# A change to a kernel

A Trainium2 kernel in raw Bass. Each change is traced through the code before it is run; then its result is given, and at the end why.

## The inputs

From the reference program:

~~~python
D_MODEL = 1024
BATCH = 1
SEQ = 256
DEPTH = 2
CHUNK = 64
Q_BLOCK = 128
HEAD_DIM = 64
ATTN_HEADS = D_MODEL // 128
CONV_GROUPS = D_MODEL // 256
HGRN_HEADS = D_MODEL // 256
CONV_WIDTH = 3
ATTN_W = ATTN_HEADS * HEAD_DIM
CONV_C = CONV_GROUPS * HEAD_DIM
HGRN_W = HGRN_HEADS * HEAD_DIM
D_MIX = ATTN_W + CONV_C + HGRN_W
IN_SIZES = (ATTN_W, ATTN_W, ATTN_W, ATTN_HEADS,
            CONV_C, CONV_C, CONV_C,
            HGRN_W, HGRN_W, HGRN_W, HGRN_W)
D_IN = sum(IN_SIZES)
IN_SPLITS = [int(v) for v in np.cumsum(IN_SIZES)[:-1]]
D_FF = (7 * D_MODEL) // 2
N_EXPERTS = 8
TOP_K = 2
N_DENSE = (DEPTH + 1) // 2
N_MOE = DEPTH // 2
EPS = 1e-6
FORGET_BIAS_MEAN = 3.0
MASK_VALUE = -1e30
MASK_LOG_DECAY = -1e4
TINY = 1e-30
GRID_W = 64
A_HEADS = 8
A_KV_HEADS = 2
A_GROUP = A_HEADS // A_KV_HEADS
A_HEAD_DIM = 64
AXIAL_THETA = 10000.0
B_HEADS = 8
B_QK_DIM = 32
B_V_DIM = 2 * B_QK_DIM
B_ROT_DIM = B_QK_DIM // 4
ROPE_THETA = 500000.0
C_HEADS = 8
C_Q_RANK = 384
def setup_inputs(seed=0):
    out = dict(first_inputs(seed))
    for name, value in second_inputs(seed + 1).items():
        if name != "x":
            out[name + "_2"] = value
    return out
def setup_inputs(seed=0):
    import zlib
    import numpy as np
    out = dict(_drawn_inputs(seed))
    spreads = {}
    factors = {'hgrn_lb_logits': 6.948,
     'moe_router_b': 4.407,
     'ln1_g_2': 6.103,
     'a_q_norm_2': 8.0,
     'a_k_norm_2': 8.0,
     'b_lambda_2': 5.302,
     'b_subln_2': 8.0,
     'c_q_norm_2': 8.0,
     'c_kv_norm_2': 8.0,
     'ln2_g_2': 3.248,
     'final_g_2': 2.739}
    for name, (base, spread) in spreads.items():
        noise = np.random.default_rng([zlib.crc32(name.encode()), seed]).standard_normal(out[name].shape)
        drawn = base * np.exp(spread * noise) if base else spread * noise
        out[name] = __import__('jax').numpy.asarray(drawn.astype(out[name].dtype))
    for name, factor in factors.items():
        out[name] = (out[name] * factor).astype(out[name].dtype)
    return out
~~~

## The kernel

This version passes the check below. Parts that the changes do not touch are left out, as marked.

~~~python
import itertools
from contextlib import ExitStack
import numpy as np
import concourse.bass as bass
from concourse import mybir
F32 = mybir.dt.float32
F32R = mybir.dt.float32r
ACT = mybir.ActivationFunctionType
ALU = mybir.AluOpType
AX = mybir.AxisListType.X
P = 128
S = 256
NT = S // P
D = 1024
DK = D // P
DEPTH = 2
HD = 64
NH = 8
SLOT = [0, 2, 1, 3]
# ... lines 20 to 28 left out
LEVELS = 8
# ... lines 30 to 37 left out
QW = NOPE + ROT
# ... lines 39 to 60 left out
TABLES1 = ("tri", "cmask", "bsum", "lmask", "onehot", "lbw")
TABLES2 = ("cosA", "sinA", "rotA", "cosB", "sinB", "rotB", "cosC", "sinC", "rotC", "selC", "selCT")
class Count:
    def __init__(self):
        self.n = 0
    def next(self, k=1):
        self.n += k
        return self.n
class Counts:
    def __init__(self):
        self.of = {}
    def next(self, sem, k=1):
        return self.of.setdefault(sem.name, Count()).next(k)
    def now(self, sem):
        return self.of.setdefault(sem.name, Count()).n
class Heads:
    def __init__(self, pair, value, place, dst, keys=S, bias=None, decay=None, less=None):
        self.pair, self.value, self.place, self.dst = pair, value, place, dst
        self.keys, self.bias, self.decay, self.less = keys, bias, decay, less
class Projection:
    def __init__(self, dst, tokens=False, scale=1.0, func=ACT.Copy, then=None, layer=None, wide=None):
        self.dst, self.tokens, self.scale, self.func = dst, tokens, scale, func
        self.then, self.layer, self.wide = then, layer, wide
def build(nc, io):
    ctx = ExitStack()
    with ctx:
        def sem(name):
            return ctx.enter_context(nc.semaphore(name))
        x_loaded, small_loaded, tables_loaded, stored = (
# ... lines 90 to 102 stand in the diff
                             "hn_applied"))
        scored, biased, max_ready, exped, probs_ready, turned, pt_ready, mixed, mixed_out = (
            sem(n) for n in ("scored", "biased", "max_ready", "exped", "probs_ready", "turned", "pt_ready",
# ... lines 106 to 139 left out
        top = (nc.sbuf_base + 63) // 64 * 64
        def at(name, shape, offset, dtype=F32):
            return nc.alloc_sbuf_tensor_at(name, shape, dtype, offset=offset)
# ... lines 143 to 147 left out
        class Region:
            def __init__(self, start):
                self.top = start
            def put(self, name, shape, dtype=F32):
                t = at(name, shape, self.top, dtype)
                self.top += rows(shape)
                return t
        base = Region(top)
# ... lines 156 to 158 left out
        xT = base.put("xT", [P, DK, S])
        slow_raw = at("slow_raw", [P, UNIT], base.top)
        hT = base.put("hT", [P, DK, S])
        at_hhi = base.top
        hhi = base.put("hhi", [P, DK, S], F32R)
        at_hlo = base.top
        hlo = base.put("hlo", [P, DK, S], F32R)
# ... lines 166 to 176 stand in the diff
        selw = base.put("selw", [P, DK, 16])
        stat = base.put("stat", [P, PB, 8])
        overflow = base.put("overflow", [1, 1], mybir.dt.int32)
        arena = base.top
        PS = ctx.enter_context(nc.psum_tensor("PS", [P, 8, 512], F32))
        def banks(b, n):
            return PS[:, b:b + n, :].rearrange("p b c -> p (b c)")
        def pair(t, i):
            return t[:, 2 * i:2 * i + 2, :].rearrange("p t s -> p (t s)")
        def flat(t):
            return t[:].rearrange("p t s -> p (t s)")
        c1 = Region(arena)
        tri = c1.put("tri", [P, NT, S])
        iota = c1.put("iota", [P, P])
        at_moe = c1.top
# ... lines 192 to 198 stand in the diff
        rgs = c1.put("rgs", [P, 2, S])
        rw = Region(c1.top)
        cx = rw.put("cx", [P, 2, S])
# ... lines 202 to 207 left out
        rd = Region(rw.top)
        rk = rd.put("rk", [P, 2, S])
        rkt = rd.put("rkt", [P, NT, S])
# ... lines 211 to 222 stand in the diff
        rh = Region(rd.top)
        qe = rh.put("qe", [P, 2, LEVELS, P])
        ke = rh.put("ke", [P, 2, LEVELS, P])
        kx = rh.put("kx", [P, 2, P])
        assert rh.top <= rd.top + (PB + 2) * rows([P, 4, S])
# ... lines 228 to 251 left out
        r = Region(at_places)
        ohi = r.put("ohi", [P, D], F32R)
        olo = r.put("olo", [P, D], F32R)
        rows_hi_T = at("rows_hi_T", [P, NT, D], at_hhi, F32R)
        rows_lo_T = at("rows_lo_T", [P, NT, D], at_hlo, F32R)
        slots = small[:, 384:400]
# ... lines 258 to 268 stand in the diff
        r = Region(soft)
        chi = r.put("chi", [P, 5, S], F32R)
        clo = r.put("clo", [P, 5, S], F32R)
        r = Region(soft)
        y2hi = r.put("y2hi", [P, 12, S], F32R)
        y2lo = r.put("y2lo", [P, 12, S], F32R)
        r = Region(rp.top)
# ... lines 276 to 312 left out
        def fox_heads(l):
            jobs = []
            for t in range(NT):
                for c in range(2):
                    def head(i, c=c):
                        return 4 * c + SLOT[i]
                    def operands(i, t=t, head=head):
                        h = head(i)
                        lo = HD * (h % 2)
                        return (qkT[lo:lo + HD, h // 2, t * P:(t + 1) * P],
# ... lines 323 to 329 stand in the diff
                        dst=yT[:, 2 * c:2 * c + 2, t * P:(t + 1) * P]))
            return jobs
        def axial_heads():
            jobs = []
            for t in range(NT):
                for c in range(2):
                    def operands(i, t=t, c=c):
                        h, lo = 4 * (i // 2) + 2 * c + i % 2, HD * (i // 2)
                        return qa[lo:lo + HD, h % 4, t * P:(t + 1) * P], qa[lo:lo + HD, 4, :]
                    jobs.append(Heads(operands,
                                      value=lambda i, b: va[:, b, i // 2 * HD:(i // 2 + 1) * HD],
                                      place=lambda i: (HD * (i % 2), i // 2),
                                      dst=y2[:, c:4:2, t * P:(t + 1) * P]))
            return jobs
        def four_heads(t, c, operands, value, y_tiles, less=None):
            return Heads(lambda i: operands(4 * c + SLOT[i], t),
                         value=value and (lambda i, b: value(4 * c + SLOT[i], b)),
                         place=lambda i: (HD * (SLOT[i] % 2), SLOT[i] // 2),
                         dst=y2[:, y_tiles + 2 * c:y_tiles + 2 * c + 2, t * P:(t + 1) * P], less=less)
        def diff_heads():
            jobs = []
            for t in range(NT):
                for c in range(2):
                    for part in range(2):
                        def operands(h, t, part=part):
                            lo = HD * (h % 2) + 32 * part
# ... lines 356 to 371 left out
        def sync_program(sp):
            def load(s):
                if s >= RAW:
                    sp.wait_ge(lo_ready, s - RAW + 1)
                if U_FIRST <= s < U_SECOND:
                    src = io["wm"][MOE_ORDER[s - U_FIRST]]
                else:
                    src = io["ws"][s if s < U_FIRST else s - U_MOE]
                sp.dma_start(raw[s % RAW][:], src).then_inc(raw_landed[s % RAW], 16)
            sp.dma_start(xT[:], io["xT"]).then_inc(x_loaded, 16)
# ... lines 382 to 390 stand in the diff
            sp.wait_ge(expert_added, 4 * NE)
            flag = sp.value_load(overflow[0:1, 0:1], min_val=0, max_val=1)
            with sp.If(flag > 0):
                for r in range(1, ROUNDS):
                    with sp.Fori(0, NE) as e:
                        for i in range(PER_G * GE):
                            n = (r - 1) * U_MOE + i
                            sp.wait_ge(over_used, e * (PER_G * GE) + (n + 1))
                            sp.dma_start(slow_raw[:], io["wm"][bass.ds(e * (PER_G * GE) + i, 1), :, :].rearrange(
                                "a p n -> p (a n)")).then_inc(over_landed, 16)
                sp.wait_ge(over_added, 4 * NE * (ROUNDS - 1))
            for name in TABLES2:
                sp.dma_start(tables[name][:], io[name]).then_inc(tables_loaded, 16)
            for s in range(U_SECOND + RAW, U_ALL):
                load(s)
            for j in range(DK // 2):
                sp.wait_ge(h_scaled, 4 * 8 + j + 1)
                sp.dma_start(io["out"][:, 2 * j:2 * j + 2, :], hT[:, 2 * j:2 * j + 2, :]).then_inc(stored, 16)
            sp.wait_ge(stored, 16 * (DK // 2))
        def scalar_program(act):
# ... lines 411 to 413 left out
            def after(sem, k=1):
                act.wait_ge(sem, C.next(sem, k))
            def step(ins):
                ins.then_inc(act_chain, 1)
                act.wait_ge(act_chain, C.next(act_chain))
            def split_hi(s):
# ... lines 420 to 422 left out
                act.activation(whi[s % SPLIT][:], raw[s % RAW][:], ACT.Copy).then_inc(hi_ready, 1)
# ... lines 424 to 428 left out
            def norm(i, split=True):
                for j in range(DK // 2):
# ... lines 431 to 434 left out
                    act.activation(hT[:, 2 * j:2 * j + 2, :], xT[:, 2 * j:2 * j + 2, :], ACT.Square).then_inc(squared, 1)
                after(summed)
                act.activation(rstd, PS[:, SUMS, 0:S], ACT.Sqrt, bias=epsc[:], scale=1.0 / D).then_inc(rooted, 1)
                for j in range(DK // 2):
                    C.next(h_scaled)
                    if split:
                        act.wait_ge(h_scaled, C.now(h_scaled))
                        act.activation(hhi[:, 2 * j:2 * j + 2, :], hT[:, 2 * j:2 * j + 2, :], ACT.Copy).then_inc(h_hi, 1)
            def out_of(bank, dst, scale=1.0, func=ACT.Copy, wide=None):
                act.wait_ge(unit_used, take())
                src = PS[:, bank, :] if wide is None else PS[:, bank, :].rearrange("p (t c) -> p t c", t=wide)
                act.activation(dst, src, func, scale=scale).then_inc(drained, 1)
                C.next(drained)
# ... lines 448 to 453 left out
            def head_root(bank, rows_, scale):
                after(hn_summed)
                act.activation(rs[0:rows_, :], PS[0:rows_, bank, 0:S], ACT.Sqrt, bias=epsc[0:rows_, :],
                               scale=scale).then_inc(hn_rooted, 1)
            def head_norm(src, nt, rows_, scale, sq):
                head_square(src, sq)
                fill()
                head_root(SUMS, rows_, scale)
                fill()
            def attention(jobs, pbs, pts, fill_every=1):
# ... lines 464 to 466 left out
                for n in range(len(jobs) + 2):
                    if n < len(jobs):
                        j, pb, b, w = jobs[n], pbs[n % PB], 2 * (n % 2), jobs[n].keys
                        sp = PS[:, b:b + 2, :].rearrange("p b (h k) -> p b h k", h=2)
                        m, z = stat[:, n % PB, 0:4], stat[:, n % PB, 4:8]
                        if n >= PB:
                            act.wait_ge(turned, turned_before + turns[n - PB + (jobs[n - PB].value is None)])
# ... lines 474 to 479 left out
                    if n >= 2 and jobs[n - 2].value:
                        after(mixed)
                        act.activation(jobs[n - 2].dst, PS[:, 6, 0:2 * P].rearrange("p (t q) -> p t q", t=2),
                                       ACT.Copy).then_inc(mixed_out, 1)
# ... lines 484 to 486 left out
                    if 1 <= n <= len(jobs) and jobs[n - 1].value:
# ... lines 488 to 492 left out
                        act.activation(pts[k % 2][:, :, 0:kb, :], tp[:, :, 0:kb, :], ACT.Copy).then_inc(pt_ready, 1)
                        k += 1
            def first_mixer(l):
                out_of(6, flat(zf))
                act.wait_ge(drained, C.now(drained))
                act.activation(flat(lf), flat(zf), ACT.Sigmoid).then_inc(z_sigmoid, 1)
                act.activation(flat(rkt), flat(zf), ACT.Sigmoid, scale=-1.0).then_inc(z_sigmoid, 1)
                if l == 0:
                    after(lb_shifted)
                    act.activation(lbw[:], lbw[:], ACT.Exp).then_inc(lb_exped, 1)
# ... lines 503 to 505 left out
                step(act.activation(e, a, ACT.Exp, scale=-1.0))
                act.activation(a, e, ACT.Ln, bias=1.0).then_inc(softplus_done, 1)
                after(f_clipped)
                act.activation(lf[:], lf[:], ACT.Ln).then_inc(f_logged, 1)
                act.activation(lf2[:], lf2[:], ACT.Ln).then_inc(f_logged, 1)
                out_of(7, flat(rq), func=ACT.Silu)
                out_of(6, flat(ri))
# ... lines 513 to 519 stand in the diff
                cum_exp()
                out_of(6, pair(qkT, 1))
                out_of(7, pair(qkT, 2))
                out_of(6, pair(qkT, 3))
                act.wait_ge(drained, C.now(drained))
                head_square(qkT[:], hT[:])
# ... lines 526 to 532 left out
                act.activation(aX.rearrange("p (b s) -> p b s", b=2), PS[:, 0:2, 0:2 * P], ACT.Copy).then_inc(cross_taken, 1)
                out_of(6, flat(cb))
                after(hgrn_done)
                act.activation(pair(yT, 3), PS[:, 5, :], ACT.Copy).then_inc(hgrn_taken, 1)
# ... lines 537 to 540 left out
                act.wait_ge(mixed_out, C.now(mixed_out))
                after(conv_ready)
                head_norm(yT[:], DK, 16, 1.0 / HD, hT[:])
                for j in range(DK // 2):
# ... lines 545 to 547 left out
                    act.activation(yhi[:, 2 * j:2 * j + 2, :], yT[:, 2 * j:2 * j + 2, :], ACT.Copy).then_inc(y_hi, 1)
# ... lines 549 to 553 left out
            def swiglu():
                def up(g):
# ... lines 556 to 560 left out
                    act.activation(ahi[i][:], sil[i][:].rearrange("p (t s) -> p t s", t=2), ACT.Copy).then_inc(ff_hi, 1)
# ... lines 562 to 566 left out
            def routed(r):
                for i in range(16):
                    es, k, b = slice(4 * (i // DK), 4 * (i // DK) + 4), i % DK, i % 4 * 2
                    after(gathered)
                    act.activation(xghi[:, es, k, :], PS[:, b, :].rearrange("p (e s) -> p e s", e=4),
                                   ACT.Copy).then_inc(taken_act, 1)
                after(places_turned)
                act.activation(pm[:].rearrange("p e s -> p (e s)"), banks(0, 4), ACT.Copy).then_inc(places_taken, 1)
# ... lines 575 to 617 left out
            def second_mixer(l):
# ... lines 619 to 652 left out
                for i in range(2):
                    act.wait_ge(unit_used, take())
                    act.activation(qc[0:QW, 4 * i:4 * i + 4, :],
                                   banks(4 + 2 * i, 2).rearrange("p (h s) -> p h s", s=S)[0:QW, :, :], ACT.Copy,
                                   scale=QW ** -0.5).then_inc(drained, 1)
# ... lines 658 to 704 left out
            act.activation(rows_hi_T[:].rearrange("p t d -> p (t d)"), banks(0, 4), ACT.Copy).then_inc(rows_hi, 1)
# ... lines 706 to 720 left out
        def vector_program(dve):
# ... lines 722 to 724 left out
            def after(sem, k=1):
                dve.wait_ge(sem, C.next(sem, k))
            def step(ins):
                ins.then_inc(dve_chain, 1)
                dve.wait_ge(dve_chain, C.next(dve_chain))
            def split_lo(s):
                dve.wait_ge(hi_ready, s + 1)
                dve.tensor_tensor(wlo[s % SPLIT][:], raw[s % RAW][:], whi[s % SPLIT][:].bitcast(F32),
                                  ALU.subtract).then_inc(lo_ready, 1)
# ... lines 734 to 738 left out
            def norm(i, split=True):
# ... lines 740 to 742 left out
                for j in range(DK // 2 + 1):
# ... lines 744 to 748 left out
                    if j and split:
                        ts = slice(2 * j - 2, 2 * j)
                        after(h_hi)
                        dve.tensor_tensor(hlo[:, ts, :], hT[:, ts, :], hhi[:, ts, :].bitcast(F32),
                                          ALU.subtract).then_inc(h_ready, 1)
            def drain():
                take()
                C.next(drained)
            def fill(n=1):
                for _ in range(min(n, len(fillers))):
                    f = fillers.pop(0)
                    drain()
                    if f.then == "conv":
# ... lines 762 to 768 stand in the diff
                    after(hn_spread)
                    for t in range(t0, min(t0 + 2, nt)):
                        ins = dve.scalar_tensor_tensor(
                            out=dst[:, t, :], in0=dst[:, t, :], scalar=gain(t),
                            in1=PS[:, b, (t - t0) * S:(t - t0 + 1) * S], op0=ALU.mult, op1=ALU.mult)
                    ins.then_inc(hn_applied, 1)
                    C.next(hn_applied)
            def head_norm(dst, nt, rows_, gain, banks4):
                fill()
                head_inverse(rows_)
                fill()
                head_apply(dst, nt, gain, banks4)
            def rope(buf, nt, n, which, tmp):
# ... lines 782 to 787 left out
                dve.tensor_tensor(tmp, out[0:n, 0:nt, :], wide(sin), ALU.mult).then_inc(rope_taken, 1)
# ... lines 789 to 792 left out
            def attention(jobs, pbs, fill_every=1):
# ... lines 794 to 796 left out
                for n in range(len(jobs) + 2):
                    if n < len(jobs):
                        j, pb, b, w = jobs[n], pbs[n % PB], 2 * (n % 2), jobs[n].keys
                        sp = PS[:, b:b + 2, :].rearrange("p b (h k) -> p b h k", h=2)
                        m, z = stat[:, n % PB, 0:4], stat[:, n % PB, 4:8]
                        after(scored)
                        if j.bias:
                            if n >= PB:
                                dve.wait_ge(turned, turned_before + turns[n - PB])
                            for i in range(4):
                                col, mask = j.bias(i)
# ... lines 808 to 817 left out
                    if n < len(jobs):
# ... lines 819 to 829 left out
                        if j.value is None:
                            dve.wait_ge(probs_ready, C.now(probs_ready))
            def lower_bounds():
# ... lines 833 to 836 left out
                dve.tensor_tensor(b, b, m, ALU.subtract).then_inc(lb_shifted, 1)
# ... lines 838 to 846 left out
            def short_conv(l):
                w = vec1(l, "conv").rearrange("p (t j) -> p t j", t=2)
                dve.wait_ge(drained, C.now(drained))
# ... lines 850 to 856 left out
                dve.tensor_tensor(pair(yT, 2), flat(cb), flat(cy), ALU.mult).then_inc(conv_ready, 1)
            def levels(t, vs):
                for v in vs:
# ... lines 860 to 863 left out
                    dve.tensor_tensor(dst.rearrange("p (b g s) -> p b g s", b=2, g=2),
                                      PS[:, b:b + 2, 0:2 * P].rearrange("p b (g s) -> p b g s", g=2), mask,
                                      ALU.mult).then_inc(level_masked, 1)
# ... lines 867 to 870 left out
            def decayed(t):
# ... lines 872 to 877 left out
                C.next(decayed_ready)
            def first_mixer(l):
                drain()
                z, a, e = (ft[:, i, :].rearrange("p (t h) -> p t h", t=NT) for i in range(3))
                fb = vec1(l, "fbias").unsqueeze(1).to_broadcast([P, NT, NH])
                after(flogit_done)
                dve.tensor_tensor(z, PS[:, 5, 0:NT * NH].rearrange("p (t h) -> p t h", t=NT), fb,
# ... lines 885 to 890 stand in the diff
                after(z_sigmoid, 2)
                step(dve.tensor_tensor(lf[:], lf[:], om, ALU.mult))
                step(dve.tensor_tensor(lf[:], lf[:], lb, ALU.add))
                dve.tensor_tensor(rkt[:], rkt[:], om, ALU.mult)
                step(dve.tensor_scalar(lf2[:], lf[:], TINY, 1.0 / LN_CUT, ALU.max, ALU.mult))
                dve.tensor_scalar(lf2[:], lf2[:], 1.0, None, ALU.min)
                dve.tensor_scalar(lf[:], lf[:], LN_CUT, None, ALU.max).then_inc(f_clipped, 1)
                after(softplus_done)
                dve.scalar_tensor_tensor(out=lsf[:], in0=z, scalar=0.0, in1=a, op0=ALU.min,
                                         op1=ALU.subtract).then_inc(lsf_ready, 1)
                after(f_logged, 2)
# ... lines 902 to 907 stand in the diff
                after(rk_ready)
                decayed(0)
# ... lines 910 to 914 left out
                dve.wait_ge(decayed_ready, C.now(decayed_ready))
# ... lines 916 to 921 left out
                head_apply(qkT, 8, lambda t: qs1[:] if t < 4 else vec1(l, "kg"), [4, 5])
                levels(1, (2, 3, 4))
# ... lines 924 to 930 stand in the diff
                g = vec1(l, "mix_gain")
                head_norm(yT, DK, 16, lambda t: g[:, t:t + 1], [4, 5])
                dve.wait_ge(hn_applied, C.now(hn_applied))
                dve.tensor_tensor(pair(yT, 3), pair(yT, 3), flat(rgs), ALU.mult).then_inc(y_gated, 1)
                for j in range(DK // 2):
                    ts = slice(2 * j, 2 * j + 2)
                    after(y_hi)
                    dve.tensor_tensor(ylo[:, ts, :], yT[:, ts, :], yhi[:, ts, :].bitcast(F32),
                                      ALU.subtract).then_inc(y_split, 1)
# ... lines 940 to 947 left out
            def swiglu():
                def up(g):
# ... lines 950 to 954 left out
                    dve.tensor_tensor(sil[i][:], sil[i][:], PS[:, 5 + 2 * i, :], ALU.mult).then_inc(act_mult, 1)
                    after(ff_hi)
                    dve.tensor_tensor(alo[i][:], sil[i][:].rearrange("p (t s) -> p t s", t=2),
                                      ahi[i][:].bitcast(F32), ALU.subtract).then_inc(ff_ready, 1)
# ... lines 959 to 965 left out
            def router():
# ... lines 967 to 979 left out
                dve.tensor_tensor(ex, lg, m.unsqueeze(2).to_broadcast([P, NT, NE]), ALU.subtract).then_inc(logits_less, 1)
# ... lines 981 to 994 left out
                dve.tensor_tensor(ex, ex, m.unsqueeze(2).to_broadcast([P, NT, NE]), ALU.mult).then_inc(gates_ready, 1)
# ... lines 996 to 1089 left out
            def second_mixer(l):
# ... lines 1091 to 1120 left out
                C.next(drained, 4)
                rope(qc[0:QW, :, :], NH, QW, "C", hT[0:QW, :, :])
                attention(latent_heads(), pb2)
                for n in range(3):
                    after(y_hi)
                    dve.tensor_tensor(y2lo[:, 4 * n:4 * n + 4, :], y2[:, 4 * n:4 * n + 4, :],
                                      y2hi[:, 4 * n:4 * n + 4, :].bitcast(F32), ALU.subtract).then_inc(y_split, 1)
                for jj in range(2):
                    for n in range(3):
# ... lines 1130 to 1132 left out
                        for i in range(2):
                            dst = pair(mg, 2 * jj + i)
                            dve.tensor_tensor(dst if n == 0 else gs[i][:], pair(sg, 4 * n + 2 * jj + i),
                                              PS[:, b + i, :], ALU.mult).then_inc(gated, 1)
# ... lines 1137 to 1144 left out
                    for i in range(2):
                        after(merged_hi)
                        ts = slice(4 * jj + 2 * i, 4 * jj + 2 * i + 2)
                        dve.tensor_tensor(mlo[:, ts, :], mg[:, ts, :], mhi[:, ts, :].bitcast(F32),
                                          ALU.subtract).then_inc(merged_ready, 1)
                project_to_x()
            def relu_ffn():
                def up(g):
# ... lines 1153 to 1155 left out
                    dve.tensor_tensor(rl[i][:], rl[i][:], rl[i][:], ALU.mult).then_inc(relu_squared, 1)
                    after(ff_hi)
                    dve.tensor_tensor(blo[i][:], rl[i][:].rearrange("p (t s) -> p t s", t=2),
                                      bhi[i][:].bitcast(F32), ALU.subtract).then_inc(ff_ready, 1)
# ... lines 1160 to 1166 left out
            dve.memset(ones[:], 1.0).then_inc(consts_set, 1)
            dve.memset(epsc[:], EPS).then_inc(consts_set, 1)
# ... lines 1169 to 1184 left out
                for r in range(1, ROUNDS):
                    over_round(r)
            for l in range(DEPTH):
# ... lines 1188 to 1193 stand in the diff
            norm(8, split=False)
        def tensor_program(pe):
# ... lines 1196 to 1200 left out
            def after(sem, k=1):
                pe.wait_ge(sem, C.next(sem, k))
            def empty(b, n, sem):
                emptied[b:b + n] = [(sem, C.next(sem))] * n
            def claim(b, n=1):
                for sem, value in dict.fromkeys(x for x in emptied[b:b + n] if x):
                    pe.wait_ge(sem, value)
                emptied[b:b + n] = [None] * n
            def mm(out, a, b, start, stop):
                return pe.matmul(out, a, b, start=start, stop=stop, skip_group_check=True)
# ... lines 1211 to 1221 left out
            def split_in_pairs(sem):
                for j in range(DK // 2):
                    coming[2 * j] = (sem, C.next(sem))
# ... lines 1225 to 1264 left out
            def head_sums(nt, sel_of, rows_, sq, bank):
                claim(bank)
                after(hn_squared)
                for t in range(nt):
                    ins = mm(PS[0:rows_, bank, 0:S], sel_of(t), sq[:, t, :], t == 0, t == nt - 1)
                ins.then_inc(hn_summed, 1)
                empty(bank, 1, hn_rooted)
            def head_spread(nt, selT_of, rows_, banks4):
                after(hn_inverse)
                for t0 in range(0, nt, 2):
# ... lines 1275 to 1281 stand in the diff
                fill()
                head_sums(nt, sel_of, rows_, sq, SUMS)
                fill()
                head_spread(nt, selT_of, rows_, banks4)
# ... lines 1286 to 1292 left out
            def attention(jobs, pbs, pts, fill_every=1):
                before = C.now(probs_ready)
                C.next(probs_ready, len(jobs))
                turns = weighs = 0
                for n in range(len(jobs) + 2):
                    if n < len(jobs):
# ... lines 1299 to 1309 stand in the diff
                            C.next(exped)
                        else:
                            empty(b, 2, exped)
                    if n >= 2 and jobs[n - 2].value:
                        j, pt = jobs[n - 2], pts[weighs % 2]
# ... lines 1315 to 1325 stand in the diff
                        fill()
                    if 1 <= n <= len(jobs) and jobs[n - 1].value:
                        j = jobs[n - 1]
                        buf = pbs[(n - 1 - (j.less is not None)) % PB]
# ... lines 1330 to 1341 left out
            def forget_logits(l):
                wf = vec1(l, "wf").rearrange("p (k h) -> p k h", k=DK)
                claim(5)
                pe.wait_ge(h_scaled, C.now(h_scaled))
# ... lines 1346 to 1349 left out
                ins.then_inc(flogit_done, 1)
                empty(5, 1, flogit_taken)
            def forget_sums():
                claim(4, 2)
                after(lsf_ready)
                for t in range(NT):
                    for b in range(t + 1):
                        mm(PS[:, 5, t * NH:(t + 1) * NH], tri[:, b, t * P:(t + 1) * P], lsf[:, b, :], b == 0, b == t)
                for b in range(NT):
# ... lines 1359 to 1365 stand in the diff
                kp = PS[:, 4, :].rearrange("p (g s) -> p g s", g=2)
                for g in range(2):
                    for t in range(NT):
                        ins = pe.transpose(kp[:, g, t * P:(t + 1) * P], rkt[:, t, g * P:(g + 1) * P], ident[:])
# ... lines 1370 to 1379 left out
            def levels(t, vs):
                for v in vs:
# ... lines 1382 to 1385 left out
                    for h in range(4):
                        lo, g = HD * (h % 2), h // 2
# ... lines 1388 to 1393 left out
            def across():
                claim(0, 2)
                for h in range(4):
                    lo, g = HD * (h % 2), h // 2
# ... lines 1398 to 1401 left out
            def recurrence_out():
                claim(5)
                after(level_added, NT * (LEVELS - 1))
                pe.wait_ge(cross_taken, C.now(cross_taken))
                for h in range(4):
                    lo = HD * (h % 2)
                    for t in range(NT):
# ... lines 1409 to 1413 left out
                        ins = mm(out, ri[:, t, vs], aT[:, t, hs], t == 0, True)
                ins.then_inc(hgrn_done, 1)
                empty(5, 1, hgrn_taken)
            def first_mixer(l):
                project(unit_tok, 6)
                forget_logits(l)
                project(unit_T, 7)
# ... lines 1421 to 1426 stand in the diff
                decay_sums(0)
                project(unit_T, 6)
# ... lines 1429 to 1438 left out
                head_spread(8, lambda t: selT[:, t, :], 16, [4, 5])
# ... lines 1440 to 1442 left out
                across()
                project(unit_T, 6)
# ... lines 1445 to 1451 stand in the diff
                split_in_pairs(y_split)
                project_to_x(yhi, ylo)
            def project_to_x(hi, lo):
                for j in range(DK // 2):
                    unit_T(j, hi, lo)
# ... lines 1457 to 1487 left out
            def router():
# ... lines 1489 to 1491 left out
                pe.wait_ge(h_scaled, C.now(h_scaled))
# ... lines 1493 to 1553 left out
            def experts():
# ... lines 1555 to 1591 left out
                for n in range(1, NG):
                    up(n)
                    if n % GE == 1 and n > 1:
                        pe.wait_ge(out_lo, C.now(out_lo))
# ... lines 1596 to 1603 left out
                pe.wait_ge(out_lo, C.now(out_lo))
# ... lines 1605 to 1635 left out
            def second_mixer(l):
# ... lines 1637 to 1652 left out
                pe.wait_ge(va_ready, C.now(va_ready))
                attention(axial_heads(), pb2, pt2)
                fill(max(0, len(fillers) - 15))
                qkb_done = C.now(drained)
                fill()
                claim(0, 4)
                pe.wait_ge(drained, qkb_done)
                rope(qkb[:], 8, P, "B")
                after(rope_done)
# ... lines 1662 to 1668 stand in the diff
                C.next(rope_done)
                fill(len(fillers))
                after(latent_ready)
# ... lines 1672 to 1739 left out
                    over_round(r)
            emptied[0:8] = [None] * 8
            for l in range(DEPTH):
# ... lines 1743 to 1748 stand in the diff
            norm(8, split=False)
        with nc.Block() as block:
            block.sync(sync_program)
# ... lines 1752 to 1754 left out
def constants():
# ... lines 1756 to 1761 left out
    bsum = np.zeros((P, NT, LEVELS, P), f)
    lmask = np.zeros((P, LEVELS, P), f)
# ... lines 1764 to 1786 left out
    row, col = angles(pos // 64, 32, 10000.0), angles(pos % 64, 32, 10000.0)
# ... lines 1788 to 1790 left out
    for which, (n, sp) in spans.items():
# ... lines 1792 to 1801 left out
    selw = np.zeros((P, DK, 16), f)
# ... lines 1803 to 1819 left out
def pack(inp):
# ... lines 1821 to 1857 left out
    two = lambda v: np.concatenate([v, v])[:, None]
# ... lines 1859 to 1866 left out
    v2 = []
# ... lines 1868 to 1880 left out
def kernel(**inputs):
# ... lines 1882 to 1885 left out
    io = {k: nc.dram_tensor(f"in_{k}", a.shape, F32, kind="ExternalInput").ap() for k, a in arrays.items()}
    io["out"] = nc.dram_tensor("out_T", (P, DK, S), F32, kind="ExternalOutput").ap()
# ... lines 1888 to 1891 left out
~~~

## The check

Each version is built for the chip and then run in the instruction-level simulator with its race detector on. The run must end, and the outputs must be finite and agree with the reference within bounds. A version can fail by a data race, a semaphore race, a deadlock, NaN or inf, wrong values, a read of memory that it has not written, or a refusal by the build. The simulator fills memory that was never written with NaN and refuses most reads of bytes that still belong to an earlier tile.

## Change 1, to the kernel above

~~~diff
--- before.py
+++ after.py
@@ -90,13 +90,13 @@
             sem(n) for n in ("x_loaded", "small_loaded", "tables_loaded", "out_stored"))
         raw_landed = [sem(f"raw_landed{i}") for i in range(RAW)]
         hi_ready, lo_ready, unit_used = sem("hi_ready"), sem("lo_ready"), sem("unit_used")
-        consts_set, act_chain, dve_chain = sem("consts_set"), sem("act_chain"), sem("dve_chain")
+        selectors_cast, consts_set, act_chain, dve_chain = sem("selectors_cast"), sem("consts_set"), sem("act_chain"), sem("dve_chain")
         squared, summed, rooted = sem("squared"), sem("summed"), sem("rooted")
         h_scaled, h_hi, h_ready, x_added = sem("h_scaled"), sem("h_hi"), sem("h_ready"), sem("x_added")
         drained = sem("projection_drained")
-        flogit_done, flogit_taken, softplus_done, lsf_ready, dcum_done, decay_taken = (
+        flogit_done, flogit_taken, softplus_done, lsf_ready, dcum_done, decay_taken, decay_rest = (
             sem(n) for n in ("flogit_done", "flogit_taken", "softplus_done", "lsf_ready", "dcum_done",
-                             "decay_taken"))
+                             "decay_taken", "decay_rest"))
         lb_shifted, lb_exped = sem("lb_shifted"), sem("lb_exped")
         hn_squared, hn_summed, hn_rooted, hn_inverse, hn_spread, hn_applied = (
             sem(n) for n in ("hn_squared", "hn_summed", "hn_rooted", "hn_inverse", "hn_spread",
@@ -166,11 +166,13 @@
         v1 = base.put("v1", [P, DEPTH, V1N])
         v2 = base.put("v2", [P, DEPTH, V2N])
         vx = base.put("vx", [P, 8 + 64 + 8 + 64])
-        selT = base.put("selT", [16, DK, P])
+        selT = base.put("selT", [16, DK, P], F32R)
         ident = base.put("ident", [P, P])
         ones = base.put("ones", [P, P])
         epsc = base.put("epsc", [P, 1])
         rs = base.put("rs", [16, S])
+        rs_hi = at("rs_hi", [16, S], base.top, F32R)
+        rs_lo = at("rs_lo", [16, S], base.top + 4 * S, F32R)
         small = base.put("small", [P, 512])
         rstd = small[:, 0:S]
         qs1 = base.put("qs1", [P, 1])
@@ -192,7 +194,7 @@
         cmask = c1.put("cmask", [P, NT, S])
         bsum = c1.put("bsum", [P, NT, LEVELS * P])
         lmask = c1.put("lmask", [P, LEVELS, P])
-        onehot = c1.put("onehot", [NH, NH, P])
+        onehot = c1.put("onehot", [NH, NH, P], F32R)
         lbw = c1.put("lbw", [P, DEPTH, S])
         lbl = c1.put("lbl", [P, DEPTH, S])
         yT = c1.put("yT", [P, DK, S])
@@ -211,12 +213,16 @@
         lf = rd.put("lf", [P, NT, S])
         lf2 = rd.put("lf2", [P, NT, S])
         cy = rd.put("cy", [P, 2, S])
+        r = Region(rd.top)
+        selT_in = r.put("selT_in", [16, DK, P])
+        onehot_in = r.put("onehot_in", [NH, NH, P])
         ra = Region(rd.top)
         pb1 = [ra.put(f"pb1{i}", [P, 4, S]) for i in range(PB)]
         pt1 = [ra.put(f"pt1{i}", [P, 4, NT, P]) for i in range(2)]
         qkT = ra.put("qkT", [P, 8, S])
         vtok = ra.put("vtok", [P, NT, 512])
-        nd = ra.put("nd", [NH, S])
+        nd_hi = ra.put("nd_hi", [NH, S], F32R)
+        nd_lo = ra.put("nd_lo", [NH, S], F32R)
         lsf = ra.put("lsf", [P, NT, NH])
         dq = ra.put("dq", [P, NT, NH])
         ft = ra.put("ft", [P, 3, NT * NH])
@@ -258,11 +264,13 @@
         gates = small[:, 32:48]
         gsl = small[:, 400:408]
         c2 = Region(arena)
-        tables = {n: c2.put(n, io[n].shape) for n in TABLES2}
+        tables = {n: c2.put(n, io[n].shape) for n in TABLES2[:-1]}
+        selCT = c2.put("selCT", io["selCT"].shape, F32R)
         nlam = c2.put("nlam", [P, 4])
         y2 = c2.put("y2", [P, 12, S])
         sg = c2.put("sg", [P, 24, S])
         soft = c2.top
+        tables["selCT"] = at("selCT_in", io["selCT"].shape, soft)
         rp = Region(soft)
         pb2 = [rp.put(f"pb2{i}", [P, 4, S]) for i in range(PB)]
         pt2 = [rp.put(f"pt2{i}", [P, 4, NT, P]) for i in range(2)]
@@ -323,7 +331,7 @@
                                 qkT[lo:lo + HD, 4 + h // 2, 0:(t + 1) * P])
                     jobs.append(Heads(
                         operands, keys=(t + 1) * P,
-                        decay=lambda i, t=t, head=head: (onehot[:, head(i), :], nd[:, 0:(t + 1) * P]),
+                        decay=lambda i, nd, t=t, head=head: (onehot[:, head(i), :], nd[:, 0:(t + 1) * P]),
                         bias=lambda i, t=t, head=head: (dq[:, t, head(i):head(i) + 1], cmask[:, t, 0:(t + 1) * P]),
                         value=lambda i, b, head=head: vtok[:, b, head(i) * HD:(head(i) + 1) * HD],
                         place=lambda i: (HD * (SLOT[i] % 2), SLOT[i] // 2),
@@ -382,9 +390,9 @@
             sp.dma_start(v1[:], io["v1"]).then_inc(x_loaded, 16)
             load(0)
             load(1)
-            for name, t in (("v2", v2), ("vx", vx), ("selT", selT), ("ident", ident), ("selw", selw), ("iota", iota)):
+            for name, t in (("v2", v2), ("vx", vx), ("selT", selT_in), ("ident", ident), ("selw", selw), ("iota", iota)):
                 sp.dma_start(t[:], io[name]).then_inc(small_loaded, 16)
-            for name, t in zip(TABLES1, (tri, cmask, bsum, lmask, onehot, lbw)):
+            for name, t in zip(TABLES1, (tri, cmask, bsum, lmask, onehot_in, lbw)):
                 sp.dma_start(t[:], io[name]).then_inc(small_loaded, 16)
             for s in range(2, U_SECOND + RAW):
                 load(s)
@@ -513,7 +521,7 @@
                 after(dcum_done)
                 act.activation(dq[:], PS[:, 5, 0:NT * NH].rearrange("p (t h) -> p t h", t=NT),
                                ACT.Copy).then_inc(decay_taken, 1)
-                act.activation(nd[:], PS[0:NH, 4, 0:S], ACT.Copy, scale=-1.0).then_inc(decay_taken, 1)
+                act.activation(nd_hi[:], PS[0:NH, 4, 0:S], ACT.Copy, scale=-1.0).then_inc(decay_taken, 1)
                 out_of(7, pair(qkT, 0))
                 after(rk_turned)
                 act.activation(flat(rk), PS[:, 4, :], ACT.Copy).then_inc(rk_ready, 1)
@@ -762,7 +770,10 @@
                         short_conv(f.layer)
             def head_inverse(rows_):
                 after(hn_rooted)
-                dve.reciprocal(rs[0:rows_, :], rs[0:rows_, :]).then_inc(hn_inverse, 1)
+                step(dve.reciprocal(rs[0:rows_, :], rs[0:rows_, :]))
+                step(dve.tensor_copy(rs_hi[0:rows_, :], rs[0:rows_, :]))
+                dve.tensor_tensor(rs_lo[0:rows_, :], rs[0:rows_, :], rs_hi[0:rows_, :].bitcast(F32),
+                                  ALU.subtract).then_inc(hn_inverse, 1)
             def head_apply(dst, nt, gain, banks4):
                 for t0 in range(0, nt, 2):
                     b = banks4[(t0 // 2) % len(banks4)]
@@ -885,6 +896,9 @@
                                   ALU.add).then_inc(flogit_taken, 1)
                 if l == 0:
                     after(small_loaded, 16 * 12)
+                    dve.tensor_copy(selT[:], selT_in[:])
+                    dve.tensor_copy(onehot[:], onehot_in[:]).then_inc(selectors_cast, 1)
+                    after(selectors_cast)
                     lower_bounds()
                 lb = lbl[:, l, :].unsqueeze(1).to_broadcast([P, NT, S])
                 om = lbw[:, l, :].unsqueeze(1).to_broadcast([P, NT, S])
@@ -902,6 +916,9 @@
                 dve.tensor_tensor(lf[:], lf[:], lf2[:], ALU.add).then_inc(decays_ready, 1)
                 drain()
                 drain()
+                after(decay_taken, 2)
+                dve.scalar_tensor_tensor(out=nd_lo[:], in0=PS[0:NH, 4, 0:S], scalar=-1.0, in1=nd_hi[:].bitcast(F32),
+                                         op0=ALU.mult, op1=ALU.subtract).then_inc(decay_rest, 1)
                 drain()
                 step(dve.tensor_scalar(qs1[:], vec1(l, "qg"), HD ** -0.5, None, ALU.mult))
                 drain()
@@ -924,7 +941,6 @@
                 drain()
                 levels(1, (5, 6, 7))
                 drain()
-                after(decay_taken, 2)
                 fillers.extend(waiting_projections1(l))
                 attention(fox_heads(l), pb1)
                 fill(len(fillers))
@@ -1188,6 +1204,7 @@
                 norm(4 + 2 * l)
                 if l == 0:
                     after(tables_loaded, 16 * len(TABLES2))
+                    dve.tensor_copy(selCT[:], tables["selCT"][:]).then_inc(selectors_cast, 1)
                 second_mixer(l)
                 norm(5 + 2 * l)
                 relu_ffn()
@@ -1275,7 +1292,9 @@
                     b = banks4[(t0 // 2) % len(banks4)]
                     claim(b)
                     for t in range(t0, min(t0 + 2, nt)):
-                        ins = mm(PS[:, b, (t - t0) * S:(t - t0 + 1) * S], selT_of(t), rs[0:rows_, :], True, True)
+                        out = PS[:, b, (t - t0) * S:(t - t0 + 1) * S]
+                        mm(out, selT_of(t), rs_hi[0:rows_, :], True, False)
+                        ins = mm(out, selT_of(t), rs_lo[0:rows_, :], False, True)
                     ins.then_inc(hn_spread, 1)
                     empty(b, 1, hn_applied)
             def head_norm(nt, sel_of, selT_of, rows_, sq, banks4):
@@ -1299,11 +1318,13 @@
                         j, b, w = jobs[n], 2 * (n % 2), jobs[n].keys
                         sp = PS[:, b:b + 2, :].rearrange("p b (h k) -> p b h k", h=2)
                         claim(b, 2)
-                        for i in range(4):
-                            out = sp[:, i // 2, i % 2, 0:w]
-                            ins = mm(out, *j.pair(i), True, j.decay is None)
-                            if j.decay:
-                                ins = mm(out, *j.decay(i), False, True)
+                        for i in (0, 2, 1, 3):
+                            ins = mm(sp[:, i // 2, i % 2, 0:w], *j.pair(i), i % 2 == 0, j.decay is None)
+                        if j.decay:
+                            for i in range(4):
+                                out = sp[:, i // 2, i % 2, 0:w]
+                                mm(out, *j.decay(i, nd_hi), False, False)
+                                ins = mm(out, *j.decay(i, nd_lo), False, True)
                         ins.then_inc(scored, 1)
                         if j.bias:
                             empty(b, 2, biased)
@@ -1315,11 +1336,14 @@
                         weighs += 1
                         claim(6)
                         after(pt_ready)
-                        for i in range(4):
-                            lo, col = j.place(i)
+                        low, high = (sorted((i for i in range(4) if j.place(i)[0] == lo), key=lambda i: j.place(i)[1])
+                                     for lo in (0, HD))
+                        for two in zip(low, high):
                             for b in range(j.keys // P):
-                                ins = mm(PS[lo:lo + HD, 6, col * P:(col + 1) * P], j.value(i, b), pt[:, i, b, :],
-                                         b == 0, b == j.keys // P - 1)
+                                for i in two:
+                                    lo, col = j.place(i)
+                                    ins = mm(PS[lo:lo + HD, 6, col * P:(col + 1) * P], j.value(i, b), pt[:, i, b, :],
+                                             b == 0, b == j.keys // P - 1)
                         ins.then_inc(mixed, 1)
                         empty(6, 1, mixed_out)
                     if n % fill_every == 0:
@@ -1359,7 +1383,8 @@
                     ins = mm(PS[0:NH, 4, 0:S], lsf[:, b, :], tri[:, b, :], b == 0, b == NT - 1)
                 ins.then_inc(dcum_done, 1)
                 empty(5, 1, decay_taken)
-                empty(4, 1, decay_taken)
+                C.next(decay_taken)
+                empty(4, 1, decay_rest)
             def keys_turned():
                 claim(4)
                 after(decays_ready)
@@ -1421,6 +1446,7 @@
                 project(unit_tok, 6)
                 if l == 0:
                     after(small_loaded, 16 * 12)
+                    after(selectors_cast)
                 forget_sums()
                 project(unit_T, 7)
                 keys_turned()
@@ -1445,7 +1471,7 @@
                 recurrence_out()
                 fillers.extend(waiting_projections1(l))
                 pe.wait_ge(hn_applied, C.now(hn_applied))
-                pe.wait_ge(decay_taken, C.now(decay_taken))
+                pe.wait_ge(decay_rest, C.now(decay_rest))
                 attention(fox_heads(l), pb1, pt1)
                 fill(len(fillers))
                 head_norm(DK, lambda t: selw[:, t, :], lambda t: selT[:, t, :], 16, hT, [4, 5])
@@ -1662,7 +1688,7 @@
                 attention(diff_heads(), pb2, pt2, fill_every=2)
                 head_norm(4, lambda t: selw[:, t, :], lambda t: selT[:, t, :], 16, hT, [4, 5])
                 fill(max(0, len(fillers) - 12))
-                head_norm(5, lambda t: tables["selC"][:, t, :], lambda t: tables["selCT"][:, t, :], 16, hT, [4, 5])
+                head_norm(5, lambda t: tables["selC"][:, t, :], lambda t: selCT[:, t, :], 16, hT, [4, 5])
                 fill()
                 claim(0, 1)
                 rope(cc[0:QW, 5:6, :], 1, QW, "C")
@@ -1743,6 +1769,7 @@
                 norm(4 + 2 * l)
                 if l == 0:
                     after(tables_loaded, 16 * len(TABLES2))
+                    after(selectors_cast)
                 second_mixer(l)
                 norm(5 + 2 * l)
                 relu_ffn()
~~~

### Trace

1. The hunks, in order.
- New semaphores `selectors_cast`, `decay_rest`.
- `selT`, `onehot`, `selCT` become F32R. They are filled by VectorE copies from staging tensors `selT_in`, `onehot_in` (at `rd.top`) and `selCT_in` (at `soft`).
- `rs_hi` at `base.top` and `rs_lo` at `base.top + 4 * S`, both placed with `at`, just before `small`.
- `nd` becomes `nd_hi`, `nd_lo`; the `decay` lambda takes the half as an argument.
- Sync loads go to the staging tensors.
- ScalarE writes `nd_hi` from bank 4; VectorE writes `nd_lo` from bank 4 and increments `decay_rest`.
- `head_inverse` splits `rs`; `after(decay_taken, 2)` moves earlier on VectorE.
- `head_spread` uses two matmuls per tile; score and value matmuls are reordered; bank 4 is released by `decay_rest`.
- TensorE waits on `selectors_cast` twice.

2. What do `rs_hi` and `rs_lo` alias? `at` does not advance `base.top`, so `small` [P, 512] starts at the same offset. `rs_hi` covers bytes 0 to 1023 of partitions 0 to 15, which is `small[:, 0:256]`, that is `rstd`. `rs_lo` covers bytes 1024 to 2047, columns 256 to 511. These include `slots` (384:400) and `gsl` (400:408); `gates` (32:48) lies under `rs_hi`.

3. Is `rstd` live when `head_inverse` writes? `rstd` is written by `act.activation(rstd, ...).then_inc(rooted, 1)` and used by the VectorE scaling that increments `h_scaled`. ScalarE waits `h_scaled` for all four pairs inside `norm`, and later runs `head_root`, which increments `hn_rooted`. VectorE runs `after(hn_rooted)` before writing `rs_hi`. The chain h_scaled → ScalarE → hn_rooted closes the write after those reads.

4. The reverse: the next `rstd` write against TensorE's reads of `rs_hi`. ScalarE runs `after(summed)`, and `summed` comes from a later matmul. The Trainium skill, TensorE: Matmul & The Clock Gate, states that matmuls start and end in program order, so the spread reads are finished. The router's use of `small` comes after that norm, and the next `head_inverse` comes after norm 4. In the next `head_inverse`, the write of `rs_hi` follows `hn_rooted` ← `hn_summed`, a matmul issued after the previous spread. Inside the function two `step` calls order reciprocal, copy and subtract.

5. Staging at `rd.top`. `selT_in` and `onehot_in` are each 8 × 128 × 4 = 4096 bytes per partition, so together 8192 bytes. These alias `pb1[0]`, `pb1[1]` (4096 bytes each) and `qe` (2 × 8 × 128 × 4 = 8192 bytes). The copies follow `after(small_loaded, 16 * 12)`; the DMA count is still 6 + 6 = 12. Only the second copy increments `selectors_cast`, and VectorE waits on it. The first copy has no increment of its own, but it precedes the second on a strict FIFO queue and has no data dependence on it. Who first overwrites those bytes? `qe` is written in the decay stage, after TensorE's `decay_sums(0)`, which TensorE issues after its own `after(selectors_cast)`. The exact writer lines are left out; the printed order puts them downstream of that wait.

6. `selCT_in` at `soft`. The DMA is issued after `expert_added` (or `over_added`), so the first-stage arena is free, as for the other tables. It aliases `pb2`, `chi` and `y2hi`. Norm 4 touches only base tensors. VectorE copies after `tables_loaded`, and TensorE waits for the copy before `second_mixer`; every writer of those aliases depends on matmuls of `second_mixer`. Counts for `selectors_cast`: VectorE increments to 1 and waits 1; TensorE waits 1; the second copy raises it to 2; TensorE waits 2. Each wait has one meeting increment.

7. Bank 4 and the decay split. In `forget_sums`, `empty(5, 1, decay_taken)` records 1 for layer 0, and `C.next(decay_taken)` takes TensorE's count to 2. Layer 1 gives 3 and 4, matching two ScalarE increments per layer. VectorE waits `decay_taken` ≥ 2 (then 4), so ScalarE's read of bank 4 is complete and `nd_hi` is written before VectorE reads both: no two-engine bank collision. `keys_turned` runs `claim(4)` on `decay_rest` ≥ 1, then 2.

8. A cycle? VectorE's `drain()` only counts. Its order is `decays_ready`, then the wait on `decay_taken`, then `decay_rest`. ScalarE reaches `decay_taken` after `out_of(7, rq)`, `out_of(6, ri)` and `after(dcum_done)`. Those projections and `forget_sums` precede `keys_turned` on TensorE, and `lsf_ready` was given before. Units also need `lo_ready` from `split_lo`, driven by `take()`. VectorE has made three drains (zf, rq, ri) before the new wait, as many as ScalarE's three `out_of` calls before `decay_taken`. ScalarE therefore needs no unit whose split VectorE issues later. The body of `take()` is left out.

9. The removed wait guarded `dq` for the bias step; the moved wait covers it earlier. `pe.wait_ge(decay_rest, ...)` implies `decay_taken` 2, so both halves are ready.

10. Score flags. The Trainium skill, PSUM — Partial Sum Buffer, states that a start clears the written-bits of the whole bank on the written quadrants, and that a matmul without start overwrites where bits are clear. With b = 0, i = 0 starts bank 0 (columns 0..w−1) and i = 2 starts bank 1. Then i = 1 and i = 3 write columns 256.. without start on clear bits and overwrite. All outputs span 128 partitions. No later start occurs, so the eight decay matmuls add onto set bits. For w = 128 and w = 256 the columns stay disjoint.

11. Row tiles in one bank? For `fox_heads`, SLOT gives heads 0, 2, 1, 3: i = 0, 1 use rows 0–63 into bank b, and i = 2, 3 use rows 64–127 into b + 1. Each bank sees one row tile, and `axial_heads` (`HD * (i // 2)`) and `diff_heads` pair the same way. The decay matmuls on rows 0–7 reach bank b + 1 at decay i = 2, four matmuls after the row-64 write of i = 3. In the old order such a matmul came directly after it, so the gap is now wider.

12. Value matmuls. For fox, places are i0 (0,0), i1 (0,1), i2 (64,0), i3 (64,1); pairs are (0,2), (1,3). Interleaved groups sit on partitions 0–63 and 64–127, different quadrants, so their starts are independent. The second pair starts after the first is complete; data stays. Axial gives pairs (0,1), (2,3), also two and two.

13. Spread: start with `rs_hi`, add `rs_lo`, per tile, sequentially; correct sum. Operands: both sides are F32R, written by compute engines, as `hhi`/`hlo` are; no DMA targets F32R. Mixing fp32 score matmuls with F32R decay matmuls in one group is new, and the Trainium skill does not say that it is refused. Selectors of 0/1 are exact; `nd_lo` = −PS − `nd_hi` restores precision. Space grows by 1024 bytes in `ra`.

14. No fault certain on the printed lines was found. The riskiest new accesses are the `rs_hi`/`rs_lo` writes over `small`, closed by `after(hn_rooted)`, and the start-less score matmuls, closed by `i % 2 == 0` per bank. Residual risks are a race on the `selT` copy without its own increment, and a build refusal of an F32R form. The forecast is a pass.

Verdict before the run: it passes the check (chance of passing: 70 in 100).

### Result

The version passed the check. It also gave the right result on a Trainium2 chip.

## Why change 1 passed

A near version failed with a data race:

~~~text
RaceCondition: Single-core race (core 0)
WRITE(pb10_103) without proper synchronization with prior op READ(selT_in_101) which is DVE instruction #20, but this WRITE is only synchronized with DVE instructions through #17.
Prior Instruction I-4784 : DVE TensorCopy wait:S[small_loaded]>=192 out=[dt.float32r@selT_67_set:[[1024, 16], [1, 1024]]] in=[dt.float32@selT_in_101_set:[[1024, 16], [1, 1024]]] 
Current Instruction I-4786 : DVE TensorTensor out=[dt.float32@pb10_103_set:[[1024, 128], [1, 256]]] in=[dt.float32@lbw_85_set:[[512, 128], [1, 256]], dt.float32@lbw_85_set+256:[[512, 128], [1, 256]]] op=AluOpType.max  update:S[dve_chain]++1
~~~

From that version to this one:

~~~diff
--- before.py
+++ after.py
@@ -899,4 +899,5 @@
                     dve.tensor_copy(selT[:], selT_in[:])
                     dve.tensor_copy(onehot[:], onehot_in[:]).then_inc(selectors_cast, 1)
+                    after(selectors_cast)
                     lower_bounds()
                 lb = lbl[:, l, :].unsqueeze(1).to_broadcast([P, NT, S])
~~~

The change was most exposed at the staging tensors. `selT_in` and then `onehot_in` are laid out from `rd.top`, as `pb1` is, so `selT_in` (8 × 128 × 4 = 4096 bytes per partition) shares its bytes with `pb1[0]`. The near version's message shows what overwrites them: I-4786, a VectorE `max` of the two halves of `lbw` into `pb10_103`, 256 fp32 per partition. It is likely the first instruction of `lower_bounds()`, whose opening lines are left out. It collides with I-4784, `dve.tensor_copy(selT[:], selT_in[:])`, which waits only for `small_loaded` ≥ 192.

The rule comes from the message: a VectorE compute instruction's write over bytes that an earlier VectorE compute instruction reads must be synchronized with that read, and queue order does not count between them. The write was covered through #17, and the read is #20. VectorE's `after(selectors_cast)` before `lower_bounds()` waits for the `onehot` copy, which follows the `selT` copy, and the checker accepted that for both. Before the change no staging tensor lay there, so that write needed no such wait.

The Trainium skill, VectorE: DVE Perf Modes, measures stale data for same-engine read-after-write and gives no write-after-read measurement. The near version on a chip: not run.

The trace in hindsight. Step 5 decided it, with the wrong writer and the wrong wait. It answers "Who first overwrites those bytes?" with "`qe` is written in the decay stage", guarded by TensorE's wait. The message shows an earlier writer, VectorE's `max` into `pb1[0]`, guarded by VectorE's own `after(selectors_cast)`, which the step mentioned without crediting. In step 11, "four matmuls after the row-64 write of i = 3" is off by one: four lie between, so it is the fifth. Step 8 opens with "VectorE's `drain()` only counts", but the printed `drain()` calls `take()`, which the same step says drives `split_lo`. Steps 5, 6 and 8 rested on left-out lines. The result settles both doubts of step 14: the build accepted the F32R forms, and the `selT` copy without its own increment raised no race.

To carry over. When a staging tensor is placed over scratch that is used later, find the next writer of those bytes under every alias, starting with the instructions that follow the copy on the same engine. Check that a semaphore wait that covers the copy's read, or on the same engine an explicit drain, stands between that read and that write.
